# A change to a kernel

A Trainium2 kernel in raw Bass. Each change is traced through the code before it is run; then its result is given, and at the end why.

## The inputs

From the reference program:

~~~python
D_MODEL = 1024
BATCH = 1
SEQ = 256
DEPTH = 2
MIX_WIDTH = D_MODEL
POOL_WIDTH = MIX_WIDTH // 2
POOL_WINDOWS = (2, 4, 8, 16)
N_POOL_GROUPS = len(POOL_WINDOWS)
POOL_GROUP = POOL_WIDTH // N_POOL_GROUPS
ATTN_WIDTH = MIX_WIDTH - POOL_WIDTH
HEAD_DIM = 64
N_HEADS = ATTN_WIDTH // HEAD_DIM
N_KV_HEADS = 2
GQA_GROUP = N_HEADS // N_KV_HEADS
WINDOW = 128
BLOCK = 128
Q_OFF = POOL_WIDTH
K_OFF = Q_OFF + N_HEADS * HEAD_DIM
V_OFF = K_OFF + N_KV_HEADS * HEAD_DIM
IN_WIDTH = V_OFF + N_KV_HEADS * HEAD_DIM
N_KEYS = 128
N_EXPERTS = N_KEYS * N_KEYS
PEER_HEADS = 8
PEER_TOPK = 16
D_KEY = 256
D_HALF = D_KEY // 2
PEER_CHUNK = 128
RMS_EPS = 1e-6
N_MOD = 6
FOX_HEADS = 8
FOX_HEAD_DIM = 64
FOX_WIDTH = FOX_HEADS * FOX_HEAD_DIM
MLA_HEADS = 8
MLA_NOPE_DIM = 64
MLA_ROPE_DIM = 32
MLA_V_DIM = 64
MLA_WIDTH = MLA_HEADS * MLA_V_DIM
D_MIX = FOX_WIDTH + MLA_WIDTH
Q_LORA_RANK = 256
KV_LORA_RANK = 128
ROPE_THETA = 10000.0
Q_BLOCK = 128
N_GROUPS = 8
EXPERTS_PER_GROUP = 4
def setup_inputs(seed=0):
    out = dict(first_inputs(seed))
    for name, value in second_inputs(seed + 1).items():
        if name != "x":
            out[name + "_2"] = value
    return out
def setup_inputs(seed=0):
    import zlib
    import numpy as np
    out = dict(_drawn_inputs(seed))
    spreads = {}
    factors = {'q_norm_g': 3.276,
     'k_norm_g': 3.165,
     'q_norm_2': 5.29,
     'fox_out_norm_2': 2.86,
     'ffn_norm_2': 2.965,
     'final_norm_2': 2.823}
    for name, (base, spread) in spreads.items():
        noise = np.random.default_rng([zlib.crc32(name.encode()), seed]).standard_normal(out[name].shape)
        drawn = base * np.exp(spread * noise) if base else spread * noise
        out[name] = __import__('jax').numpy.asarray(drawn.astype(out[name].dtype))
    for name, factor in factors.items():
        out[name] = (out[name] * factor).astype(out[name].dtype)
    return out
~~~

## The kernel

This version passes the check below. Parts that the changes do not touch are left out, as marked.

~~~python
from contextlib import ExitStack
from math import pi
import concourse.bass as bass
from concourse import mybir
F32 = mybir.dt.float32
BF16 = mybir.dt.bfloat16
I32 = mybir.dt.int32
U32 = mybir.dt.uint32
ALU = mybir.AluOpType
ACT = mybir.ActivationFunctionType
AX = mybir.AxisListType.X
P = 128
D = 1024
KT = D // P
T = 256
# ... lines 16 to 22 left out
HD = 64
# ... lines 24 to 28 left out
PH = 8
TOPK = 16
SLOTS = PH * TOPK
# ... lines 32 to 38 left out
CHUNK = 4096
NCHUNK = 4
# ... lines 41 to 50 left out
NQ = 4
HQ = PH // NQ
NBANK = 6
# ... lines 54 to 85 left out
    for first, (tt, c, pieces) in table.items():
# ... lines 87 to 92 left out
def psum_jobs():
    jobs, order, count = {}, [], {"v": 0, "s": 0}
    last = {}
    def add(name, who, banks=tuple(range(NBANK))):
        at = min(banks, key=lambda b: jobs[last[b]][0] if b in last else b - NBANK)
        jobs[name] = (len(order), at, who, count[who], last.get(at))
        last[at] = name
        order.append(name)
        count[who] += 1
    def halves(kind, l, tt, banks=ALL):
        for half in range(2):
            add((kind, l, tt, half), "s", banks)
    def scores(l, tt, banks=ALL):
        for b in range(2 * (tt + 1)):
            add(("asc", l, tt, b), "v", banks)
    def values(l, tt, banks=ALL):
# ... lines 109 to 111 left out
    def heads(l, tt, banks=ALL):
# ... lines 113 to 225 left out
        for tt in range(TT):
# ... lines 227 to 232 left out
        for tt in range(l == 0, TT):
            halves("bhT", l, tt)
            add(("rest", l, tt), "v")
        for tt in range(l == 0, TT):
# ... lines 237 to 239 left out
        for tt in range(TT):
            add(("cT", l, tt), "s")
        for tt in range(TT):
            add(("fv", l, tt), "s")
        for tt in range(TT):
# ... lines 245 to 258 left out
        for tt in range(TT):
# ... lines 260 to 305 left out
GIVEN_BACK = FIRST_GIVEN_BACK + [name for name, _ in CHUNKS if name not in FIRST_GIVEN_BACK]
# ... lines 307 to 317 left out
def slot_buffers():
    buf, prev, loads = [], [], []
# ... lines 320 to 322 left out
    for n, b in enumerate(order):
        prev.append(seen.get(b))
        seen[b] = n
        buf.append(b)
        loads.append(buf.count(b))
    return buf, prev, loads
# ... lines 329 to 336 left out
):
# ... lines 338 to 340 left out
    with ExitStack() as ctx:
# ... lines 342 to 345 left out
        arena = sb("arena", NCHUNK * CHUNK + 12288)
        mod = sb("mod", 12288)
# ... lines 348 to 359 left out
        SSQ = sb("SSQ", 32)[:]
        RT = sb("RT", 32)[:]
        RS = sb("RS", 32)[:]
        SV = sb("SV", 6 * 16)[:].rearrange("p (a t h) -> p a t h", a=6, t=TT)
        MX, NM, DEN, RD, SE, EXS = (SV[:, i] for i in range(6))
        SINK = sb("SINK", NH)[:]
        COND = sb("COND", KT)[:]
        CONDS = sb("CONDS", 4 * KT + 4)[:]
        EPST = sb("EPST", 1)[:]
        IOTA = sb("IOTA", TOPK)[:]
        COS = sb("COS", TT * 16)[:].rearrange("p (t f) -> p t f", t=TT)
        SIN = sb("SIN", TT * 16)[:].rearrange("p (t f) -> p t f", t=TT)
        DOT = sb("DOT", RING)[:]
        ACTV = sb("ACTV", RING)[:]
        GACT = sb("GACT", RING)[:]
        GSUM = sb("GSUM", PH)[:]
        UNUSED = sb("UNUSED", 1)[:]
        SLOT = sb("SLOT", 2 * BT)[:]
        PLAN = sb("PLAN", 16, I32)[:]
        RW = sb("RW", 64)[:]
        def view(buf, at, pattern, **kw):
            n = 1
            for v in kw.pop("shape"):
                n *= v
            return buf[:, at:at + n].rearrange(pattern, **kw)
        G0 = NCHUNK * CHUNK
        ring = [arena[:, s * CHUNK:(s + 1) * CHUNK] for s in range(NCHUNK)]
        def g3(at, a, b, buf=arena, base=G0):
            return buf[:, base + at:base + at + a * b].rearrange("p (a b) -> p a b", a=a)
        MODL = [mod[:, l * 6144:(l + 1) * 6144] for l in range(DEPTH)]
        def mrow(l, i):
            return MODL[l][:, i * D:(i + 1) * D]
        def gv(at, n):
            return arena[:, G0 + at:G0 + at + n]
        def parts(ap, a):
            return ap.rearrange("p (a b) -> p a b", a=a)
        chunk_at = ring + [mod[:, 6144:10240], mod[:, 10240:12288], gv(8704, 2048), mod[:, 5832:9928]]
        NGAIN = [[gv(0, D), mod[:, 11264:12288]], [HR[:, 0], HR[:, 1]]]
        PROJ = [[gv(0, IN_A), gv(IN_A, IN_A)], [mod[:, 0:IN_A], mod[:, 4864:6144]]]
        KD = [[gv(2560, 256), gv(2816, 256)], [mod[:, 1280:1536], mod[:, 4608:4864]]]
        KD = [[ap.rearrange("p (k u d) -> p k u d", k=NKV, u=2) for ap in row] for row in KD]
        QT = [[gv(3072, 512), gv(3584, 512)], [mod[:, 1536:2048], mod[:, 1536:2048]]]
        QT = [[parts(ap, 4) for ap in row] for row in QT]
        KTA = [parts(gv(4096, 512), NKV), parts(mod[:, 2048:2560], NKV)]
        S_A = [[gv(4608, 1024), gv(5632, 2048)], [mod[:, 2560:3584], mod[:, 6144:8192]]]
        QSQ = [[ap[:, 0:640] for ap in row] for row in S_A]
        S_A = [[parts(ap, NH) for ap in row] for row in S_A]
        PT_A = [[gv(7680, 1024), gv(8704, 1024)], [mod[:, 3584:4608], mod[:, 2560:3584]]]
        POOLT = [[parts(ap[:, 0:512], 4) for ap in row] for row in PT_A]
        PT_A = [[parts(ap, NH) for ap in row] for row in PT_A]
        SUBK = [parts(gv(10240, 256), 2), parts(mod[:, 4608:4864], 2)]
        MIXG = gv(10752, 1024)
        PSC = gv(11776, 512)
        SUBT = [parts(gv(9728, 256), 2), parts(mod[:, 1280:1536], 2)]
        QTP = [mod[:, 10240:11264], mod[:, 2560:3584]]
        QTP = [[parts(ap[:, i * 512:(i + 1) * 512], 4) for i in range(2)] for ap in QTP]
# ... lines 416 to 426 stand in the diff
            at = (2 * (b % 2) + which) * D
            return ring[PAIR_SLOTS[b // 2 - 2]][:, at:at + D]
        GU, GV = ([pair(b, which) for b in range(RING)] for which in range(2))
        DIAG = [tile[:, n * P:(n + 1) * P] for tile in (gv(8192, 512), JKT[:]) for n in range(DIAGS // 2)]
        BIAS = small[:, 0:2048].rearrange("p (h s) -> p h s", h=NH)
        MT = small[:, 2048:3584].rearrange("p (g t) -> p g t", g=4)
        POOLW = small[:, 3584:4096].rearrange("p (g d) -> p g d", g=4)
        QKG = small[:, 4096:4224]
        SUMS = [JKT[:], small[:, 3584:4096]]
        UQ = small[:, 0:1536].rearrange("p (k n) -> p k n", k=2)
        UKV = small[:, 1536:2560]
        FN = small[:, 2560:3584]
        ON = mod[:, 0:1024]
        FINAL = mod[:, 1024:2048]
        QG = mod[:, 2048:2304]
        KG = mod[:, 2304:2432]
        BFB = mod[:, 2432:2440]
        GR = mod[:, 2440:2760].rearrange("p (k n) -> p k n", k=KT)
        FQT = g3(2760, 4, T, mod, 0)
        FKT = g3(3784, 4, T, mod, 0)
        FV = g3(4808, TT, 512, mod, 0)
        R = g3(5832, TT, REST, mod, 0)
        CT = g3(6680, 3, T, mod, 0)
        QM = mod[:, 7448:8984].rearrange("p (t h d) -> p t h d", t=TT, h=NH)
        KM = mod[:, 8984:10520].rearrange("p (t h d) -> p t h d", t=TT, h=NH)
        UTRI = g3(10520, TT, T, mod, 0)
        CMASK = mod[:, 11032:11288]
        RTMP = mod[:, 11288:12288]
        YO = mod[:, 7448:7960]
        SELT = g3(7960, TT, P, mod, 0)
        GS = mod[:, 8216:8216 + EPG]
        GUO = g3(8472, 2, DE, mod, 0)
        SG = mod[:, 10264:10520].rearrange("p (b j t) -> p b j t", b=2, j=2)
        HH = mod[:, 8984:9240].rearrange("p (b j t) -> p b j t", b=2, j=2)
        SEL = g3(9240, TT, P, mod, 0)
        XS = mod[:, 9752:10264]
        GK = RW[:, 4:8].rearrange("p (t k) -> p t k", t=TT)
        DREL = RW[:, 8:10]
        KV = arena[:, G0:G0 + 2048].rearrange("p (t h d) -> p t h d", t=TT, h=NH)
        QMT = g3(2048, NH, T)
        DECAY = arena[:, G0 + 9216:G0 + 11264].rearrange("p (h k) -> p h k", h=NH)
        KMT = g3(4096, NH, T)
        S_B = [g3(6144, NH, P), g3(7168, NH, T)]
        PT_B = arena[:, G0 + 9216:G0 + 11264].rearrange("p (k h q) -> p k h q", k=2, h=NH)
        SQB = [arena[:, G0 + 7168 + tt * D:G0 + 7168 + (tt + 1) * D] for tt in range(TT)]
        S_M = [parts(gv(11264, 1024), NH), parts(mod[:, 2760:4808], NH)]
        STATS_M = RTMP[:, 200:264].rearrange("p (a t h) -> p a t h", a=4, t=TT)
        AN = [mod[:, 8984:10008], mod[:, 2760:3784]]
        GONE = RTMP[:, 160:176].rearrange("p (t g) -> p t g", t=TT)
        GT = RTMP[:, 640:648].rearrange("p (t e) -> p t e", t=TT)
        EXP = [arena[:, at:at + EXP_F] for at in range(CHUNK, CHUNK + EXP_RING * EXP_F, EXP_F)]
        WG = [slot[:, 0:2048].rearrange("p (k f) -> p k f", k=KT) for slot in EXP]
        WU = [slot[:, 2048:4096].rearrange("p (k f) -> p k f", k=KT) for slot in EXP]
        WD = [slot[:, 4096:6144].rearrange("p (j d) -> p j d", j=2) for slot in EXP]
# ... lines 481 to 513 left out
        gexp_in = sem("gexp_in")
# ... lines 515 to 566 left out
        def last_before(at, stop):
            return [name for name in JORDER[:J[stop][0] + 1] if J[name][1] == at][-1]
# ... lines 569 to 576 left out
        def gate_part(l, k):
            if l == 0 and k == NQ:
                return GATE[:, 1], PH
            return GATE[:, k // NQ, k % NQ * HQ * TOPK:(k % NQ + 1) * HQ * TOPK], HQ
# ... lines 581 to 589 left out
        def blocks(eng, l, body, flush, extra_counts):
# ... lines 591 to 602 left out
            def none():
                for which, done, left in extra_counts:
                    eng.wait_ge(which, done)
                    eng.sem_inc(which, left)
# ... lines 607 to 618 left out
        def _(sp):
# ... lines 620 to 637 left out
            for name, slot in CHUNKS:
# ... lines 639 to 652 left out
                if name == ("in", 1, 2, 0):
# ... lines 654 to 657 left out
                    sp.wait_ge(gexp_in, GATE_BASE[1])
# ... lines 659 to 662 left out
                if name == ("in", 1, 2, 1):
                    sp.wait_ge(gexp_in, GATE_BASE[1] + 2)
# ... lines 665 to 690 left out
                if name[0] == "bout" and name[2] == 1:
# ... lines 692 to 707 left out
                    def none():
                        for s in range(EXP_RING):
                            sp.wait_ge(expert_loaded[s], 48 * (l * NBX + NB) // EXP_RING)
                            sp.sem_inc(expert_loaded[s], 48 * NX // EXP_RING)
# ... lines 712 to 717 left out
        def _(pool):
# ... lines 719 to 730 left out
            go(pool.iota(IOTA, [[1, TOPK]], base=0, channel_multiplier=0, allow_small_or_imprecise_dtypes=True))
# ... lines 732 to 735 left out
            pool.sem_inc(consts_ready, 1)
# ... lines 737 to 750 left out
            pool.sem_inc(consts_ready, 1)
# ... lines 752 to 758 left out
            for part in (slice(0, T), slice(T, T + P)):
                n = part.stop - part.start
                go(pool.affine_select(out=MT[:, :, part], in_=MT[:, :, part], compare_op=ALU.is_ge, fill=0.0, base=0,
                                      pattern=[[0, 4], [1, n]], channel_multiplier=-1))
            sync()
            for part in (slice(0, T), slice(T, T + P)):
                n = part.stop - part.start
                for g, w in enumerate(WINDOWS):
                    go(pool.affine_select(out=MT[:, g, part], in_=MT[:, g, part], compare_op=ALU.is_ge, fill=0.0,
                                          base=w - 1, pattern=[[-1, n]], channel_multiplier=1))
            sync()
            pool.sem_inc(consts_ready, 1)
# ... lines 771 to 789 left out
            for l in range(DEPTH):
                for tt in range(TT):
                    base = (l * TT + tt) * SLOTS
                    for j in range(SLOTS):
# ... lines 794 to 796 left out
                        if j % (HQ * TOPK) == 0:
                            pool.wait_ge(idx_ready, NQ * (l * TT + tt) + j // (HQ * TOPK) + 1)
                        if PREV[n] is None:
                            if b < RING // 2:
                                arrived(pool, ("apv", l, 1))
                            else:
                                slot = PAIR_SLOTS[b // 2 - 2]
                                used(pool, [name for name, at in CHUNKS if at == slot and name[:2] in (("wq", l), ("out", l))][-1])
# ... lines 805 to 815 left out
            for l in range(DEPTH):
                if l == 0:
# ... lines 818 to 828 left out
                    pool.sem_inc(last_consts, 1)
# ... lines 830 to 834 left out
        def _(act):
# ... lines 836 to 863 left out
            def x_root(tt):
                roots[0] += 1
                act.wait_ge(squares_ready, roots[0])
                go(act.activation(HR[:, tt], X[:, tt], ACT.Square, accum_out=SSQ[:, tt:tt + 1]))
                sync()
                act.activation(RT[:, tt:tt + 1], SSQ[:, tt:tt + 1], ACT.Sqrt, bias=EPST, scale=1.0 / D).then_inc(root_ready, 1)
            def head_root(tt):
# ... lines 871 to 873 left out
                act.activation(RT[:, a:a + 10], SSQ[:, a:a + 10], ACT.Sqrt, bias=EPST, scale=1.0 / HD).then_inc(root_ready, 1)
            def y_root(tt):
# ... lines 876 to 878 left out
                act.activation(RT[:, a:a + 2], SSQ[:, a:a + 2], ACT.Sqrt, bias=EPST, scale=1.0 / 512).then_inc(root_ready, 1)
# ... lines 880 to 916 left out
            def gate_exp(l, k):
                act.wait_ge(gexp_in, GATE_BASE[l] + k + 1)
                part, n = gate_part(l, k)
                act.activation(part, part, ACT.Exp).then_inc(gexp_out, 1)
            def slot_gate(l, tt, j):
# ... lines 922 to 927 left out
                if (l == 1 or tt == 0) and j % (HQ * TOPK) == 0:
                    act.wait_ge(gates_ready, GATE_BASE[l] + NQ * tt + j // (HQ * TOPK) + 1)
# ... lines 930 to 1094 left out
            def low_rank_root():
                roots[0] += 1
                act.wait_ge(squares_ready, roots[0])
                go(act.activation(RT[:, 0:2], SSQ[:, 0:2], ACT.Sqrt, bias=EPST, scale=1.0 / QL))
                act.activation(RT[:, 2:4], SSQ[:, 2:4], ACT.Sqrt, bias=EPST, scale=1.0 / KVL).then_inc(root_ready, 1)
                sync()
            def out_root(tt):
                roots[0] += 1
                act.wait_ge(squares_ready, roots[0])
                act.activation(RT[:, 16 * tt:16 * tt + 16], SSQ[:, 16 * tt:16 * tt + 16], ACT.Sqrt, bias=EPST,
# ... lines 1105 to 1187 left out
        def _(pe):
# ... lines 1189 to 1192 left out
            def release():
                pe.sem_inc(chunk_used, 1)
            def weights_first(name, l, wname, c, cols, first, final):
# ... lines 1196 to 1199 left out
                for j in range(2):
                    at = cols + j * P
                    for k in range(KT):
                        last = pe.matmul(bank(name)[:, j * T:(j + 1) * T], w[:, k, at:at + P], HT[:, k, :],
# ... lines 1204 to 1206 left out
            def modulation_sums(l, n):
                third, rows = divmod(n, 4)
                loaded(pe, ("ada", l, n))
                if (l, n) == (0, 0):
                    pe.wait_ge(cond_ready, 1)
                    pe.wait_ge(acc_zeroed, 3)
                if (l, n) == (0, 8):
                    pe.wait_ge(modulation_summed, 1)
                if (l, n) == (1, 0):
                    taken(pe, last_before(NEXT_SUMS_BANK, ("out", 0, 0, 1)))
                w = chunk_at[CH[("ada", l, n)][1]].rearrange("p (k n) -> p k n", k=2)
                group = range(4 * third, 4 * third + 4) if l == 0 else range(12)
                for k in range(2):
                    at = 2 + 4 * (2 * rows + k) - third
                    for c in range(4):
                        last = pe.matmul(SUM_BANK(l, third)[32 * c:32 * c + 4, :], CONDS[:, at:at + 4],
                                         w[:, k, c * 512:(c + 1) * 512], start=(n == group[0] and k == 0),
                                         stop=(n == group[-1] and k == 1), skip_group_check=True)
                last.then_inc(chunk_used, 1)
# ... lines 1226 to 1258 left out
            def project_out(l, tt, c):
                product("out", "yT", l, tt, c, 512)
            def pool_means(l, tt):
# ... lines 1262 to 1265 left out
                for g in range(4):
                    to = bank(("pool", l, tt))[:, g * P:(g + 1) * P]
                    for src in range(tt + 1):
                        at = T if src else tt * P
                        last = pe.matmul(to, PROJ[l][src][:, g * P:(g + 1) * P], MT[:, g, at:at + P],
# ... lines 1271 to 1292 left out
            def head_scores(l, tt):
# ... lines 1294 to 1296 left out
                for b in range(NH // per):
                    name = ("asc", l, tt, b)
                    begin(name)
                    for j in range(per):
                        h = first_head(b, per) + 2 * j
                        at = HD * (h % 2)
                        last = pe.matmul(bank(name)[:, j * nk:(j + 1) * nk], QT[l][tt][at:at + HD, h // 2, :],
                                         KTA[l][at:at + HD, h // (NH // NKV), 0:nk], start=True, stop=True)
# ... lines 1305 to 1315 left out
            def head_values(l, tt):
                begin(("apv", l, tt))
                taken(pe, ("apT", l, tt, 2 * (tt + 1) - 1))
                for h in range(NH):
                    for kt in range(tt + 1):
                        at = 1152 + h // 4 * HD
                        last = pe.matmul(bank(("apv", l, tt))[:, h * HD:(h + 1) * HD], PT_A[l][kt][:, h, :],
                                         PROJ[l][kt][:, at:at + HD], start=(kt == 0), stop=(kt == tt))
# ... lines 1324 to 1387 left out
            def slots_of_tile0(l):
                turn_rows("yT", l, 1)
                modulation_sums(1, 6)
                project_out(l, 1, 0)
                modulation_sums(1, 7)
                project_out(l, 1, 1)
                for j in range(SLOTS):
                    if j in NEXT_SUMS_AT:
                        modulation_sums(1, NEXT_SUMS_AT[j])
# ... lines 1397 to 1405 left out
            def slots_beside_first_mixer():
                l = 1
                pe.wait_ge(sums_read, 2)
                for j in range(SLOTS):
# ... lines 1410 to 1429 left out
                    if j in OUT_AT:
                        project_out(l, 0, OUT_AT[j])
# ... lines 1432 to 1440 left out
            def slots_beside_second_mixer():
                l = 1
                pe.wait_ge(sums_read, 4)
                for j in range(SLOTS):
# ... lines 1445 to 1448 left out
                    if j == 17:
                        pool_means(l, 1)
                    if j == 20:
                        pool_mix(l, 1)
                    if j == 27:
                        turn_heads(l, 1)
                    if j == 30:
                        head_scores(l, 1)
                    if piece_at(NEXT_WQ_AT, j):
                        query(l, *piece_at(NEXT_WQ_AT, j))
                    if j - 2 in NEXT_WQ_DONE:
                        key_scores(l, *NEXT_WQ_DONE[j - 2])
                    if j == 42:
                        turn_probs(l, 1)
                    if j == 46:
                        head_values(l, 1)
                    if j == 58:
                        turn_rows("yT", l, 1)
                    if j in OUT2_AT:
                        project_out(l, 1, OUT2_AT[j])
                    if j == 76:
                        turn_rows("h2T", l, 1)
                    slot_add(l, 0, j)
            for n in range(4):
                modulation_sums(0, n)
            for n in range(4):
                modulation(0, n)
            turn_rows("hT", 0, 0)
            project_in(0, 0, 0)
            project_in(0, 0, 1)
            modulation_sums(0, 4)
            project_in(0, 0, 2)
            turn_rows("hT", 0, 1)
            modulation_sums(0, 5)
            pool_means(0, 0)
            project_in(0, 1, 0)
            turn_heads(0, 0)
            pool_mix(0, 0)
            head_scores(0, 0)
            modulation_sums(0, 6)
            project_in(0, 1, 1)
            modulation_sums(0, 7)
            modulation_sums(0, 8)
            project_in(0, 1, 2)
            turn_probs(0, 0)
            pool_means(0, 1)
            head_values(0, 0)
            for n in range(4, 8):
                modulation(0, n)
            modulation_sums(0, 9)
            pool_mix(0, 1)
            turn_heads(0, 1)
            modulation_sums(0, 10)
# ... lines 1502 to 1517 stand in the diff
            modulation_sums(1, 4)
            head_values(0, 1)
            modulation_sums(1, 5)
            slots_of_tile0(0)
            slots_beside_first_mixer()
            slots_beside_second_mixer()
            pe.wait_ge(sums_read, 2 * (TT + 1))
            for j in range(SLOTS):
                if piece_at(LAST_WQ_AT, j):
                    query(1, *piece_at(LAST_WQ_AT, j))
                if j - 2 in LAST_WQ_DONE:
                    key_scores(1, *LAST_WQ_DONE[j - 2])
                if j == 68:
                    turn_rows("bhT", 0, 0)
                if j == REST_AT:
                    taken(pe, ("bhT", 0, 0, 1))
                if REST_AT <= j < REST_AT + PIECES:
                    rows_by(("rest", 0, 0), "bin", 0, 0, 3, REST, False, j - REST_AT, PIECES)
                if QUERIES_AT <= j < QUERIES_AT + PIECES:
                    queries_of(0, 0, j - QUERIES_AT, PIECES)
                slot_add(1, 1, j)
            def heads_of(kind, l, score, first=None):
                for tt in range(TT):
                    nk = (tt + 1) * P
                    per = 512 // nk
                    for b in range(NH // per):
                        name = (kind + "sc", l, tt, b)
                        begin(name)
                        if first:
                            heads = slice(first_head(b, per), first_head(b, per) + 2 * per - 1, 2)
                            first(bank(name).rearrange("p (h s) -> p h s", h=per), heads, nk)
                        for j in range(per):
                            h = first_head(b, per) + 2 * j
                            last = score(bank(name)[:, j * nk:(j + 1) * nk], h, tt, nk)
                        last.then_inc(psum_ready, 1)
            def turn_attention(kind, l, tt, S):
                probs[0] += NH
                pe.wait_ge(probs_ready, probs[0])
                for b in PROB_ORDER[tt]:
                    name = (kind + "pT", l, tt, b)
                    begin(name)
                    kt, h = divmod(4 * b, NH)
                    for j in range(4):
                        last = pe.transpose(bank(name)[:, j * P:(j + 1) * P],
                                            S[tt][:, h + j, kt * P:(kt + 1) * P], IDENT)
                    last.then_inc(psum_ready, 1)
            def values_of(kind, l, tt, value):
                begin((kind + "pv", l, tt))
                for h in range(NH):
                    if h % 4 == 0:
                        for kt in range(tt + 1):
                            taken(pe, (kind + "pT", l, tt, 2 * kt + h // 4))
                    for kt in range(tt + 1):
# ... lines 1571 to 1580 left out
            for l in range(DEPTH):
# ... lines 1582 to 1616 left out
                def fox_score(to, h, tt, nk):
                    at = HD * (h % 2)
                    return pe.matmul(to, FQT[at:at + HD, h // 2, tt * P:(tt + 1) * P], FKT[at:at + HD, h // 2, 0:nk],
# ... lines 1620 to 1706 left out
                def spread_rows(i, tt, at):
# ... lines 1708 to 1710 left out
                    elif at == 0:
                        pe.wait_ge(added, 2 * TT * i + (2 * TT * l * NGB + 2))
                    for c in range(2):
                        half = slice(c * BT, (c + 1) * BT)
                        last = pe.matmul(PS[:, at + c, :], SELT[half, tt, :], YO[half], start=True, stop=True)
# ... lines 1716 to 1761 left out
        def _(dve):
# ... lines 1763 to 1771 left out
            def step(ins):
                go(ins)
                sync()
# ... lines 1775 to 1789 left out
            def valued_by(kind, l, tt, at, sums, one_over):
# ... lines 1791 to 1794 left out
                dve.tensor_tensor(HR[:, tt, at:at + 512].rearrange("p (h d) -> p h d", h=NH),
# ... lines 1796 to 1809 left out
            def reduced(table, turn, quarter):
# ... lines 1811 to 1819 left out
                dve.sem_inc(trig_in, 1)
# ... lines 1821 to 1838 left out
            def ask_root():
                dve.sem_inc(squares_ready, 1)
# ... lines 1841 to 1844 left out
            def modulated(l, tt, i):
                have_root(tt, tt + 1)
                step(dve.scalar_tensor_tensor(HR[:, tt], X[:, tt], RS[:, tt:tt + 1], mrow(l, i + 1), ALU.mult, ALU.mult))
                dve.tensor_tensor(HR[:, tt], HR[:, tt], mrow(l, i), ALU.add).then_inc(rows_ready, 2)
            def head_squares(l, tt):
                if tt == 0:
                    dve.wait_ge(mixer_params, 16 * 7 * (l + 1))
                taken(dve, ("in", l, tt, 2))
                a = 2 + 10 * tt
                qk = PROJ[l][tt][:, POOL:POOL + 640]
                step(dve.tensor_tensor(QSQ[l][tt], qk, qk, ALU.mult))
                step(dve.tensor_reduce(SSQ[:, a:a + 10], QSQ[l][tt].rearrange("p (h d) -> p h d", d=HD), AX, ALU.add))
                ask_root()
            def head_rows(l, tt):
                a = 2 + 10 * tt
                have_root(a, a + 10)
                heads = PROJ[l][tt][:, POOL:POOL + 640].rearrange("p (h d) -> p h d", d=HD)
                step(dve.tensor_tensor(heads, heads, RS[:, a:a + 10].unsqueeze(2).broadcast_to([P, 10, HD]), ALU.mult))
                q = heads[:, 0:NH]
                dve.tensor_tensor(q, q, QKG[:, 0:HD].unsqueeze(1).broadcast_to([P, NH, HD]), ALU.mult).then_inc(qk_ready, 1)
                for u in range(2):
                    dve.tensor_tensor(KD[l][tt][:, :, u, :], heads[:, NH:NH + NKV],
                                      QKG[:, HD:2 * HD].unsqueeze(1).broadcast_to([P, NKV, HD]), ALU.mult).then_inc(qk_ready, 1)
            def mixed(l, tt):
                arrived(dve, ("mix", l, tt))
                dve.tensor_tensor(HR[:, tt, 0:512], bank(("mix", l, tt)), PSC, ALU.mult).then_inc(evac["v"], 1)
            def scored(l, tt):
                if l == 0 and tt == 0:
                    dve.wait_ge(bias_ready, NH)
                S = S_A[l][tt]
                nk = (tt + 1) * P
                per = 512 // nk
                for b in range(NH // per):
                    name = ("asc", l, tt, b)
                    arrived(dve, name)
                    heads = slice(first_head(b, per), first_head(b, per) + 2 * per - 1, 2)
                    dve.scalar_tensor_tensor(S[:, heads, :], bank(name).rearrange("p (h s) -> p h s", h=per), HD ** -0.5,
                                             BIAS[:, heads, 2 * P - nk:2 * P], ALU.mult, ALU.add).then_inc(evac["v"], 1)
                taken(dve, name)
                step(dve.tensor_reduce(MX[:, tt], S, AX, ALU.max))
                step(dve.tensor_tensor(MX[:, tt], MX[:, tt], SINK, ALU.max))
                step(dve.tensor_tensor(SE[:, tt], SINK, MX[:, tt], ALU.subtract))
                dve.tensor_scalar(NM[:, tt], MX[:, tt], -1.0, None, ALU.mult).then_inc(negmax_ready, 1)
            def valued(l, tt):
                dve.wait_ge(probs_ready, (NH + 1) * (TT * l + tt + 1))
                step(dve.tensor_tensor(DEN[:, tt], DEN[:, tt], EXS[:, tt], ALU.add))
                step(dve.reciprocal(RD[:, tt], DEN[:, tt]))
                name = ("apv", l, tt)
                arrived(dve, name)
                dve.tensor_tensor(HR[:, tt, 512:1024].rearrange("p (h d) -> p h d", h=NH),
                                  bank(name).rearrange("p (h d) -> p h d", h=NH),
                                  RD[:, tt, :].unsqueeze(2).broadcast_to([P, NH, HD]), ALU.mult).then_inc(evac["v"], 1)
            def y_squares(l, tt):
                taken(dve, ("apv", l, tt))
                for half in range(2):
                    y = HR[:, tt, half * 512:(half + 1) * 512]
                    n = 22 + 2 * tt + half
                    step(dve.tensor_tensor_reduce(QSQ[l][tt][:, 0:512], y, y, 1.0, 0.0, ALU.mult, ALU.add, SSQ[:, n:n + 1]))
                ask_root()
            def y_rows_of(l, tt):
                have_root(22 + 2 * tt, 24 + 2 * tt)
                for half in range(2):
                    y = HR[:, tt, half * 512:(half + 1) * 512]
                    n = 22 + 2 * tt + half
                    dve.scalar_tensor_tensor(y, y, RS[:, n:n + 1], MIXG[:, half * 512:(half + 1) * 512],
                                             ALU.mult, ALU.mult).then_inc(rows_ready, 1)
            def mixer_added(l, tt, c):
                name = ("out", l, tt, c)
                arrived(dve, name)
                part = slice(c * 512, (c + 1) * 512)
                gated = HR[:, tt, 0:512]
                dve.tensor_tensor(gated, bank(name), mrow(l, 2)[:, part], ALU.mult).then_inc(evac["v"], 1)
                taken(dve, name)
                step(dve.tensor_tensor(X[:, tt, part], X[:, tt, part], gated, ALU.add))
                if c == 1:
                    ask_root()
            def best16(n, values, vals, idxs):
                for a in range(n):
                    go(dve.max(vals[:, a, 0:8], values[:, a, :]))
                sync()
                for a in range(n):
                    go(dve.max_index(idxs[:, a, 0:8], vals[:, a, 0:8], values[:, a, :]))
                sync()
                for a in range(n):
                    go(dve.match_replace(values[:, a, :], vals[:, a, 0:8], values[:, a, :], LOWEST))
                sync()
                for a in range(n):
                    go(dve.max(vals[:, a, 8:16], values[:, a, :]))
                sync()
# ... lines 1934 to 1952 stand in the diff
                    flat = OH.rearrange("p h k c -> p (h k) c")
                    places = BF.rearrange("p h k -> p (h k)")
                    step(dve.tensor_tensor(flat, places.unsqueeze(2).broadcast_to([P, HQ * TOPK, TOPK]),
                                           IOTA.unsqueeze(1).broadcast_to([P, HQ * TOPK, TOPK]), ALU.is_equal))
                    step(dve.tensor_tensor(OH, OH, f2[:, :, half, :].unsqueeze(2).broadcast_to(wide), ALU.mult))
                    step(dve.tensor_reduce(dst, OH, AX, ALU.add))
                step(dve.scalar_tensor_tensor(E1, E1, float(NKEY), E2, ALU.mult, ALU.add))
                part = slice(c * HQ * TOPK, (c + 1) * HQ * TOPK)
                dve.tensor_scalar(IDX[:, tt, part].rearrange("p (h k) -> p h k", h=HQ), E1, float(l * NEXP), None,
                                  ALU.add).then_inc(idx_ready, 1)
                step(dve.tensor_tensor(GATE[:, tt, part].rearrange("p (h k) -> p h k", h=HQ), BV,
                                       BV[:, :, 0:1].broadcast_to([P, HQ, TOPK]), ALU.subtract))
                dve.wait_ge(idx_ready, NQ * (l * TT + tt) + c + 1)
            routing = (best_of_halves, best_of_sums, expert_numbers)
            def gates(l, k):
                dve.wait_ge(gexp_out, GATE_BASE[l] + k + 1)
                part, n = gate_part(l, k)
                gate = part.rearrange("p (h k) -> p h k", h=n)
                step(dve.tensor_reduce(GSUM[:, 0:n], gate, AX, ALU.add))
                step(dve.reciprocal(GSUM[:, 0:n], GSUM[:, 0:n]))
                dve.tensor_tensor(gate, gate, GSUM[:, 0:n].unsqueeze(2).broadcast_to([P, n, TOPK]),
                                  ALU.mult).then_inc(gates_ready, 1)
                dve.wait_ge(gates_ready, GATE_BASE[l] + k + 1)
            def slot_dot(l, tt, j):
                n = (l * TT + tt) * SLOTS + j
                s = n % RING
                dve.wait_ge(u_loaded[BUF[n]], 16 * LOADS[n])
                if n:
                    dve.wait_ge(dot_ready, n)
                if n >= RING:
                    dve.wait_ge(gelu_ready, n - RING + 1)
                dve.tensor_tensor_reduce(GU[BUF[n]], GU[BUF[n]], HP[tt].rearrange("p b n -> p (b n)"), 1.0, 0.0, ALU.mult, ALU.add,
                                         DOT[:, s:s + 1]).then_inc(dot_ready, 1)
            def experts_added(l, tt, ahead=0):
                dve.wait_ge(expert_added, (l * TT + tt + 1) * SLOTS)
                dve.wait_ge(dot_ready, (l * TT + tt + 1) * SLOTS + ahead)
                gated = mod[:, 4096:4608] if (l, tt) == (0, 0) else HR[:, 1, 0:512]
                for half in range(2):
                    part = slice(half * 512, (half + 1) * 512)
                    dve.tensor_tensor(gated, PO[:, half, :], mrow(l, 5)[:, part], ALU.mult).then_inc(sums_read, 1)
                    dve.wait_ge(sums_read, 2 * (l * TT + tt) + half + 1)
                    step(dve.tensor_tensor(X[:, tt, part], X[:, tt, part], gated, ALU.add))
            def dots_done(l, tt, j):
                if j:
                    dve.wait_ge(dot_ready, (l * TT + tt) * SLOTS + j)
            def slots_of_tile0(l):
                dve.wait_ge(h_in_psum, 2 * (l * TT + 1))
                parts_done = {}
                for j in range(SLOTS):
                    for rt, c, at in ROUTE_AT:
                        if at == j:
                            parts_done[rt, c] = parts_done.get((rt, c), 0) + 1
                            routing[parts_done[rt, c] - 1](l, rt, c)
                    if j in GATES_AT:
                        dve.sem_inc(gexp_in, 1)
# ... lines 2008 to 2028 left out
            def slots_beside_first_mixer():
                l = 1
                dve.wait_ge(h_in_psum, 2 * TT)
                for j in range(SLOTS):
# ... lines 2033 to 2060 left out
                    if j in FIRST_ROUTE_AT:
                        rt, c, n = FIRST_ROUTE_AT[j]
                        routing[n](l, rt, c)
                    if j in FIRST_GATES_AT:
                        dve.sem_inc(gexp_in, 1)
# ... lines 2066 to 2068 left out
            def slots_beside_second_mixer():
                l = 1
                dve.wait_ge(h_in_psum, 2 * (TT + 1))
                for j in range(SLOTS):
# ... lines 2073 to 2088 left out
                        dots_done(l, 0, j)
                        y_squares(l, 1)
                    if j == 59:
                        y_rows_of(l, 1)
                    if j - 7 in OUT2_AT:
                        dots_done(l, 0, j)
                        mixer_added(l, 1, OUT2_AT[j - 7])
                    if j == 75:
                        modulated(l, 1, 3)
                    if j in NEXT_ROUTE_AT:
                        rt, c, n = NEXT_ROUTE_AT[j]
                        routing[n](l, rt, c)
                    if j in NEXT_GATES_AT:
                        dve.sem_inc(gexp_in, 1)
                    if j - 6 in NEXT_GATES_AT:
                        gates(l, NEXT_GATES_AT[j - 6])
                    slot_dot(l, 0, j)
            dve.memset(CONDS, 0.0).then_inc(acc_zeroed, 1)
            dve.memset(SUMS[0], 0.0).then_inc(acc_zeroed, 1)
            dve.memset(PO, 0.0).then_inc(acc_zeroed, 1)
            dve.wait_ge(acc_zeroed, 3)
            dve.wait_ge(x_loaded, 16)
            for tt in range(TT):
                ask_root()
            modulation_added(0, 0)
            for n in (2, 3):
                gain_rows(0, n, 1)
            taken(dve, ("ada", 0, 1))
            taken(dve, ("ada", 0, 3))
            for tt in range(TT):
                modulated(0, tt, 0)
            dve.wait_ge(consts_ready, 3)
            for at in (0, T):
                means = MT[:, :, at:at + P]
                dve.tensor_tensor(means, means, IDENT.unsqueeze(1).broadcast_to([P, 4, P]), ALU.subtract).then_inc(means_ready, 1)
            head_squares(0, 0)
            head_rows(0, 0)
            mixed(0, 0)
            scored(0, 0)
            modulation_added(0, 1)
            head_squares(0, 1)
            valued(0, 0)
            y_squares(0, 0)
            head_rows(0, 1)
            y_rows_of(0, 0)
            mixed(0, 1)
            dve.memset(SUMS[1], 0.0).then_inc(acc_zeroed, 1)
            taken(dve, ("ada", 0, 7))
            modulation_added(0, 2)
            mixer_added(0, 0, 0)
            mixer_added(0, 0, 1)
            for n in (8, 9):
                gain_rows(0, n, 2)
            taken(dve, ("ada", 0, 9))
# ... lines 2143 to 2154 stand in the diff
            dve.wait_ge(h_in_psum, 2 * TT * DEPTH)
            for j in range(SLOTS):
                if j == 2:
                    experts_added(1, 0, j)
                if j in LAST_ROUTE_AT:
                    rt, c, n = LAST_ROUTE_AT[j]
                    routing[n](1, rt, c)
                if j in LAST_GATES_AT:
                    dve.sem_inc(gexp_in, 1)
                if j - 4 in LAST_GATES_AT:
                    gates(1, LAST_GATES_AT[j - 4])
                if j == 48:
                    angles()
                if j == 50:
                    reduced(SIN, 0.0, 0.0)
                if j == 56:
                    reduced(COS, 0.25, pi / 2)
                if j == 62:
                    ask_root()
                if j == 67:
                    dve.wait_ge(params_loaded, 16 * 4)
                    gained(0, AN[0], rows_ready)
                if j == REST_AT + PIECES + 7:
                    rest_copied(0, 0)
                slot_dot(1, 1, j)
            experts_added(1, 1)
            dve.sem_inc(layer_done, DEPTH)
            ask_root()
            for l in range(DEPTH):
                if l:
                    dve.wait_ge(params_loaded, pb + 16 * 11 * (l + 1))
                for tt in range(l == 0, TT):
                    gained(tt, AN[l], rows_ready)
                for tt in range(l == 0, TT):
                    rest_copied(l, tt)
                taken(dve, ("rest", l, 1))
                z, az = RTMP[:, 0:16].rearrange("p (t h) -> p t h", t=TT), RTMP[:, 16:32].rearrange("p (t h) -> p t h", t=TT)
                step(dve.tensor_tensor(z, R[:, :, 0:NH], BFB.unsqueeze(1).broadcast_to([P, TT, NH]), ALU.add))
                step(dve.tensor_scalar(az, z, -1.0, None, ALU.mult))
                step(dve.tensor_tensor(az, az, z, ALU.max))
                dve.sem_inc(logsig_in, 1)
                for tt in range(TT):
                    for n, (a, b) in enumerate(((8, 8 + QL), (8 + QL, 8 + QL + KVL))):
                        y = R[:, tt, a:b]
                        step(dve.tensor_tensor_reduce(JUNK[:, 0:b - a], y, y, 1.0, 0.0, ALU.mult, ALU.add,
                                                      SSQ[:, 2 * n + tt:2 * n + tt + 1]))
                dve.wait_ge(logsig_out, l + 1)
                step(dve.tensor_scalar(z, z, 0.0, None, ALU.min))
                step(dve.tensor_tensor(z, z, az, ALU.subtract))
                step(dve.tensor_scalar(z, z, -(HD ** 0.5), None, ALU.mult))
                ask_root()
                have_root(0, 4)
                if l == 0:
                    dve.wait_ge(params_loaded, pb + 16 * 11)
# ... lines 2209 to 2237 left out
                dve.sem_inc(mla_ready, 1)
# ... lines 2239 to 2248 left out
                dve.sem_inc(mla_ready, 1)
# ... lines 2250 to 2266 left out
                for tt in range(TT):
# ... lines 2268 to 2273 left out
                    step(dve.tensor_reduce(SSQ[:, cols], SQB[tt].rearrange("p (h d) -> p h d", d=HD), AX, ALU.add))
# ... lines 2275 to 2280 left out
                for tt in range(TT):
                    for c in range(2):
                        name = ("bout", l, tt, c)
                        arrived(dve, name)
                        part = slice(c * 512, (c + 1) * 512)
                        dve.tensor_tensor(X[:, tt, part], X[:, tt, part], bank(name), ALU.add).then_inc(evac["v"], 1)
# ... lines 2287 to 2300 left out
                gidx = RTMP[:, 140:156].rearrange("p (t g) -> p t g", t=TT).bitcast(U32)
# ... lines 2302 to 2305 left out
                iidx = RTMP[:, 250:266].rearrange("p (t g) -> p t g", t=TT).bitcast(U32)
# ... lines 2307 to 2323 left out
                dve.sem_inc(router_in, 1)
# ... lines 2325 to 2365 left out
                dve.sem_inc(router_in, 1)
# ... lines 2367 to 2397 left out
                def add_rows(i, tt, at):
                    dve.wait_ge(spread, TT * i + (TT * l * NGB + tt + 1))
                    for c in range(2):
                        part = slice(c * 512, (c + 1) * 512)
                        dve.tensor_tensor(X[:, tt, part], X[:, tt, part], PS[:, at + c, :], ALU.add).then_inc(added, 1)
# ... lines 2403 to 2451 left out
    for i, (shape, dtype) in enumerate(_OUTS):
# ... lines 2453 to 2458 left out
~~~

## The check

Each version is built for the chip and then run in the instruction-level simulator with its race detector on. The run must end, and the outputs must be finite and agree with the reference within bounds. A version can fail by a data race, a semaphore race, a deadlock, NaN or inf, wrong values, a read of memory that it has not written, or a refusal by the build. The simulator fills memory that was never written with NaN and refuses most reads of bytes that still belong to an earlier tile. The race detector takes semaphore waits and drains, with what follows from them, as order. Queue order serves between TensorE's matmuls and transposes, except in the row-tile case below; on another engine it does not order a compute instruction's write after an earlier compute instruction's read, whatever the distance. It also counts as data races, when nothing orders them, two engines on one PSUM bank and 32-partition quadrant, reads included; two matmuls from different row tiles of one tiling mode into one bank and quadrant; and two Pool instructions in which different Q7 cores both read or both write the same 16 partitions, the cores being counted from each operand's start partition. A wait on an engine's compute instruction covers its earlier compute instructions. Most reads of SBUF or PSUM bytes last written under another tensor's name are refused, padding included.

## Change 1, to the kernel above

~~~diff
--- before.py
+++ after.py
@@ -416,11 +416,13 @@
         SS = [[[tt * 2048 + c * 512 for c in range(NQ)] for tt in range(TT)],
               [[1536, 3584, 512, 6144], [6656, 7168, 7680, 8192]]]
         SS = [[[parts(mod[:, at:at + 512], 4) for at in row] for row in rows] for rows in SS]
-        OH = gv(8704, 512).rearrange("p (h k c) -> p h k c", h=HQ, k=TOPK)
+        def routing_scratch(buf, at):
+            hot = buf[:, at:at + 512].rearrange("p (h k c) -> p h k c", h=HQ, k=TOPK)
+            v16, i16, f16 = (g3(at + 512 + 64 * n, 2 * HQ, TOPK, buf, 0) for n in range(3))
+            bv, bi, bu, bf, e1, e2 = (g3(at + 704 + 32 * n, HQ, TOPK, buf, 0) for n in range(6))
+            return hot, v16, i16.bitcast(U32), f16, bv, bi.bitcast(U32), bu.bitcast(U32), bf, e1, e2
+        ROUTING, FIRST_ROUTING = routing_scratch(arena, G0 + 8704), routing_scratch(mod, 512)
         CAND = parts(HR[:, 0, 0:512], HQ)
-        V16, I16, F16 = (g3(9216 + 64 * n, 2 * HQ, TOPK) for n in range(3))
-        BV, BI, BU, BF, E1, E2 = (g3(9408 + 32 * n, HQ, TOPK) for n in range(6))
-        I16, BI, BU = I16.bitcast(U32), BI.bitcast(U32), BU.bitcast(U32)
         def pair(b, which):
             if b < RING // 2:
                 return gv((2 * b + which) * D, D)
@@ -1502,16 +1504,16 @@
             turn_rows("yT", 0, 0)
             modulation_sums(0, 11)
             project_out(0, 0, 0)
+            project_out(0, 0, 1)
             modulation_sums(1, 0)
-            project_out(0, 0, 1)
             for n in range(8, 12):
                 modulation(0, n)
+            modulation_sums(1, 1)
             head_scores(0, 1)
-            modulation_sums(1, 1)
             turn_subkeys(0)
             turn_rows("h2T", 0, 0)
+            modulation_sums(1, 2)
             query(0, 0, 0)
-            modulation_sums(1, 2)
             key_scores(0, 0, 0)
             modulation_sums(1, 3)
             turn_probs(0, 1)
@@ -1934,19 +1936,24 @@
                 for a in range(n):
                     go(dve.max_index(idxs[:, a, 8:16], vals[:, a, 8:16], values[:, a, :]))
                 sync()
-            v2 = V16.rearrange("p (h q) k -> p h q k", q=2)
-            f2 = F16.rearrange("p (h q) k -> p h q k", q=2)
             wide = [P, HQ, TOPK, TOPK]
+            def scratch_of(l, tt, c):
+                return FIRST_ROUTING if (l, tt, c) == (0, 0, 0) else ROUTING
             def best_of_halves(l, tt, c):
+                _, V16, I16, F16, *_ = scratch_of(l, tt, c)
                 taken(dve, ("s", l, tt, c))
                 best16(2 * HQ, SS[l][tt][c], V16, I16)
                 step(dve.tensor_copy(F16, I16))
             def best_of_sums(l, tt, c):
+                _, V16, _, _, BV, BI, *_ = scratch_of(l, tt, c)
+                v2 = V16.rearrange("p (h q) k -> p h q k", q=2)
                 step(dve.tensor_tensor(CAND.rearrange("p h (i j) -> p h i j", i=TOPK),
                                        v2[:, :, 0, :].unsqueeze(3).broadcast_to(wide),
                                        v2[:, :, 1, :].unsqueeze(2).broadcast_to(wide), ALU.add))
                 best16(HQ, CAND, BV, BI)
             def expert_numbers(l, tt, c):
+                OH, _, _, F16, BV, BI, BU, BF, E1, E2 = scratch_of(l, tt, c)
+                f2 = F16.rearrange("p (h q) k -> p h q k", q=2)
                 for half, (op, by, dst) in enumerate(((ALU.logical_shift_right, 4, E1), (ALU.bitwise_and, 15, E2))):
                     step(dve.tensor_scalar(BU, BI, by, None, op))
                     step(dve.tensor_copy(BF, BU))
@@ -2143,12 +2150,12 @@
             taken(dve, ("ada", 0, 11))
             modulated(0, 0, 3)
             scored(0, 1)
+            for part in routing:
+                part(0, 0, 0)
+            dve.sem_inc(gexp_in, 1)
             valued(0, 1)
             y_squares(0, 1)
             y_rows_of(0, 1)
-            for part in routing:
-                part(0, 0, 0)
-            dve.sem_inc(gexp_in, 1)
             slots_of_tile0(0)
             slots_beside_first_mixer()
             slots_beside_second_mixer()
~~~

### Trace

1. The diff, in order.
   - Hunk 1: the routing scratch becomes two sets. `ROUTING` is at arena G0+8704, `FIRST_ROUTING` at mod 512.
   - Hunk 2, PE: `project_out(0, 0, 1)` goes ahead of `modulation_sums(1, 0)`, `modulation_sums(1, 1)` ahead of `head_scores(0, 1)`, and `modulation_sums(1, 2)` ahead of `query(0, 0, 0)`. This touches psum_ready, chunk_used and the sums bank.
   - Hunk 3, DVE: the routing functions take their scratch from `scratch_of`.
   - Hunk 4, DVE: routing of (0,0,0) and `sem_inc(gexp_in, 1)` go ahead of `valued(0, 1)`, `y_squares(0, 1)` and `y_rows_of(0, 1)`. This moves increments of idx_ready and gexp_in.

2. Shapes of the scratch. HQ = 8/4 = 2.
   - `hot` is 2·16·16 = 512 floats.
   - V16, I16 and F16 are 4·16 = 64 each, at at+512, +576 and +640. The six small ones are 32 each, from at+704 to at+896.
   - For the arena, 8704+512 = 9216 and 8704+704 = 9408, the old addresses.
   - For mod the range is 512:1408. The bitcasts cover I16, BI and BU as before, and the unpackings follow the returned order (hot, V16, I16, F16, BV, BI, BU, BF, E1, E2). `_, V16, _, _, BV, BI, *_` picks correctly.
   - Dtypes and engine are unchanged, so the operands stay legal.

3. Is mod 512:1408 free at the new time?
   - It holds mrow(0,0) (0:1024) and the start of mrow(0,1) (1024:2048). Their printed readers are `modulated(0, tt, 0)`, on DVE. Many `step` calls with `sync()` follow, so that read is finished.
   - `modulated(0, 0, 3)` reads rows 3 and 4, at 3072:5120. `mixer_added` reads row 2.
   - All accesses use the name mod, and each scratch view is written before it is read: `best16` fills V16 and I16, `tensor_copy` fills F16, and so on.

4. SS[0][0][1] is mod 512:1024 and SS[0][0][2] is mod 1024:1536, both inside this scratch. Can their scores land during the first routing?
   - The printed PE preamble holds only `key_scores(0, 0, 0)`. After `head_values(0, 1)` comes `slots_of_tile0`, which begins with `turn_rows("yT", l, 1)`.
   - Those rows come from `y_rows_of(0, 1)`, with `.then_inc(rows_ready, 1)`, now behind the routing on DVE. Any later key scores therefore follow the scratch's last use, and a wait on that DVE instruction covers the earlier ones. No overlap here.

5. Does the old place explain the second set? PT_A[0][1] is gv(8704,1024), read by `head_values(0, 1)`. The early routing avoids it by using mod. The later `ROUTING` users come after `valued(0, 1)`, which runs `arrived(dve, name)` for apv, so those PE reads are over.

6. CAND is HR[:, 0, 0:512], which held the h2 rows. `taken(dve, ("s", l, tt, c))` implies that the key scores, hence the query and the h2T transposes, are complete. The instruction that copies h into PSUM and raises h_in_psum is left out, so its order against CAND cannot be settled from the print.

7. PE order and chunk_used.
   - `modulation_sums` ends with `last.then_inc(chunk_used, 1)`. A single counter is read by position in GIVEN_BACK, which the diff leaves alone.
   - Two crossings could matter: out(0,0,1) with ada(1,0), and query(0,0,0) with ada(1,2). Whether `product` and `query` release a chunk on tile 0 is left out. Tile 1 uses the same projection weights shortly after.
   - The bank wait `last_before(NEXT_SUMS_BANK, ("out", 0, 0, 1))` looks at jobs up to out(0,0,1). That product is now issued before the wait, so this edge cannot make a cycle. The order of the bank jobs among themselves is unchanged.

8. Deadlock on DVE? Routing now waits for ("s",0,0,0) before `valued(0, 1)`. PE issues `key_scores(0, 0, 0)` ahead of `turn_probs(0, 1)`. `scored(0, 1)` is still ahead of the routing, so the exponentials get their inputs. Nothing printed on the path to that score needs `valued(0, 1)`. gexp_in is only raised sooner, with the same totals. No cycle is visible.

9. Now the increment that moved. `expert_numbers` raises idx_ready by `.then_inc(idx_ready, 1)`.
   - Pool at l=0, tt=0, j=0 runs `pool.wait_ge(idx_ready, NQ * (l * TT + tt) + j // (HQ * TOPK) + 1)`, that is ≥ 1.
   - Before the change, value 1 came after `y_squares(0, 1)` and `y_rows_of(0, 1)` on DVE, and `y_squares` ends its steps in `sync()`. So every gather was ordered behind them.
   - After the change, value 1 comes before `valued(0, 1)`.
   - Threshold 2 is needed only at j = 32, so 32 slots are open to Pool.

10. What other wait holds a first gather?
    - With `PREV[n] is None` and `b < RING // 2`, the line is `arrived(pool, ("apv", l, 1))`. It says that PE has finished head_values(0,1), which protects PROJ and PT_A. It says nothing of DVE work behind it.
    - RING: `PAIR_SLOTS[b // 2 - 2]` starts at b = 4, and DIAG starts at gv(8192), so RING // 2 = 4. `pair` gives gv((2b+which)·1024, 1024).
    - GU[2] is gv 4096:5120, GV[2] is 5120:6144, and GU[3] is 6144:7168.

11. Does DVE still write there?
    - S_A[0][1] is gv(5632, 2048), and QSQ[0][1] is its first 640 floats. `y_squares(0, 1)` runs `tensor_tensor_reduce(QSQ[l][tt][:, 0:512], y, y, ...)` for both halves. The write covers gv 5632:6144.
    - That is the upper half of GV[2]. GU[3] begins exactly at 6144 and is untouched.
    - The buffers from 4 up wait for `used(...)` on wq or out chunks, so the first gathers naturally fall on 0 to 3. The exact order table is left out.

12. Ordering of the two writes.
    - `y_squares` starts with `taken(dve, ("apv", l, tt))`, later than the apv arrival that frees Pool.
    - DVE side: idx_ready 1, `valued`, then two writes to 5632:6144. Pool side: idx_ready ≥ 1, apv arrived, then gather v into 5120:6144.
    - Both leave the same point and no printed semaphore joins them. The gather's bytes come from a DMA, and per the Trainium skill's DMA page only its completion semaphore gives order; DVE does not wait for that before `y_squares`.
    - Possible closure: the lines between the printed waits and the gathers are left out and might hold one more wait. The old order needed none, and the diff edits nothing on Pool.

13. At layer 1, QSQ[1][1] lies at mod 6144 and the routing is not moved, so the exposure is only in the first tile of layer 0. The SSQ, RS and MIXG accesses of the deferred DVE calls are not in gv 0:8192.

14. Weighing. The new mod scratch closes through rows_ready, and the PE reorder shows no printed break. The moved idx_ready loses the order that kept the v gather into GV[2] behind the junk output of `y_squares(0, 1)` at gv 5632:6144. The forecast is that the detector reports two unordered writes there. The smaller doubts are the unseen chunk release order and the unseen h copy.

Verdict before the run: it fails with a data race (chance of passing: 17 in 100).

### Result

The version failed with a data race.

~~~text
RaceCondition: Single-core race (core 0)
WRITE(arena) without proper synchronization with prior op WRITE(arena) that updates v_loaded2 to 16, but this WRITE only waited on v_loaded2 >= 0. The prior op is SDMA packets on SWDGE queue 0 (qPoolDynamic) engines 0,1,2,3,4,5,6,7,8,9,10,11,12,13,14,15 (#11 on engine 0).
Prior Instruction I-797 :  PL DMACopy out=[dt.float32@arena_set+21504:[[28672, 128], [1, 1024]]] in=[dt.float32@in_peer_v_dram_set:[[1024, 32768], [1, 1024]], dt.int32@IDX_set+2:[[256, 128], [1, 1]], R[Pool_last_index_795]] queue=qPoolDynamic mode=Copy oob_is_err=True cce_op=AluOpType.bypass single_packet=False ant_dge_precooked=False  update:S[v_loaded2]+=16
Current Instruction I-16860 : DVE TENSOR_TENSOR_REDUCE wait:S[evac_by_vector]>=16 out=[dt.float32@arena_set+22016:[[28672, 128], [1, 512]], dt.float32@SSQ_set+24:[[32, 128], [1, 1]]] in=[dt.float32@HR_set+1024:[[2048, 128], [1, 512]], dt.float32@HR_set+1024:[[2048, 128], [1, 512]], 0, 1] isa_opcode=174 verify=True op_name=TENSOR_TENSOR_REDUCE rd1_en=True subdim=0 shape=CustomDveShape.TTSS imm2=0.0 row=1 perf_max=0 stateful=False 
~~~

## Trying a fix

Steps 10 to 12 found it: the prior gather writes arena+21504, `GV[2]` (G0+5120), and the current DVE reduce writes 512 junk floats at +22016, `QSQ[0][1]`. Disjoint junk keeps the early `idx_ready`; `gv(8704, 512)`, read last by `head_values(0, 1)`, is free.

~~~diff
--- before.py
+++ after.py
@@ -1899,8 +1899,9 @@
             def y_squares(l, tt):
                 taken(dve, ("apv", l, tt))
+                junk = gv(8704, 512) if (l, tt) == (0, 1) else QSQ[l][tt][:, 0:512]
                 for half in range(2):
                     y = HR[:, tt, half * 512:(half + 1) * 512]
                     n = 22 + 2 * tt + half
-                    step(dve.tensor_tensor_reduce(QSQ[l][tt][:, 0:512], y, y, 1.0, 0.0, ALU.mult, ALU.add, SSQ[:, n:n + 1]))
+                    step(dve.tensor_tensor_reduce(junk, y, y, 1.0, 0.0, ALU.mult, ALU.add, SSQ[:, n:n + 1]))
                 ask_root()
             def y_rows_of(l, tt):
~~~

The junk leaves gv 0:8192, where buffers 0 to 3 lie. Its new place, `PT_A[0][1]`, is finished once apv has arrived, and later `ROUTING` writes there follow on DVE behind `sync()`. No count or allocation changes. The remaining risk is a hidden second fault: the left-out copy of h against the earlier write of `CAND`, or the unseen chunk order. The score wait likely covers the copy, so a pass is expected. Chance of passing: 84 in 100.

The patched version passed the check.

The pass confirms that the race is gone and shows no second fault; the patched version was not run on a chip. The patch cures the fault: the junk leaves the gather buffers, no wait is added, and the early routing stays whole, with nothing given up. That the place is free also rests on the left-out chunk table, since `chunk_at` holds `gv(8704, 2048)` too. The left-out copy of h was a guess, marked as likely.

## Why change 1 failed

Writes by two queues to the same bytes need a semaphore between them. The message names `v_loaded2`, and the Trainium skill's DMA page agrees: the completion semaphore shows that a DMA's data has landed. Before the change, the synced `y_squares(0, 1)` stood ahead of the increment that frees Pool. A chip can be harmed: squares landing after the gather replace the upper half of a gathered v row.

The trace in hindsight. The forecast was right, by the true cause. Steps 9 to 12 decided it, and they hold. Step 4 is inexact on one range: `SS[0][0][2]` is mod 1024:1536 and the scratch ends at 1408, so only 1024:1408 of it lies inside; its conclusion does not depend on this.

Step 12 left open whether an unseen Pool wait closes the pair; the message settles that none does. The doubts of steps 6 and 7 (the copy that raises h_in_psum against `CAND`, and chunk release on the PE) rested on left-out lines. The patched version keeps both arrangements and passes, so the simulator finds no fault there; that settles nothing about the chip. Steps 10 and 11 inferred, without the order table, that the first gathers use buffers 0 to 3; the message confirms buffer 2.

To carry over. When an increment that releases another queue's DMAs is moved ahead of work on its engine, compare, address by address, every write of the overtaken work with the bytes those DMAs read or fill, and every read of it with the bytes they fill. Each overlap needs another order through a semaphore, or separate bytes.
